# A change to a kernel

A Trainium2 kernel in Tile for eight cores. Each change is traced through the code before it is run; then its result is given, and at the end why.

## The inputs

From the reference program:

~~~python
D_MODEL = 1024
BATCH = 1
SEQ = 2048
DEPTH = 1
HEAD_DIM = 64
N_MIXERS = 4
GROUP_WIDTH = D_MODEL // N_MIXERS
N_GROUP_HEADS = GROUP_WIDTH // HEAD_DIM
MIX_WIDTH = N_MIXERS * GROUP_WIDTH
N_IN_SLICES = 13
IN_WIDTH = N_IN_SLICES * GROUP_WIDTH
DILATED_PAIRS = ((128, 1), (512, 4), (2048, 16))
ATT_BLOCK = 128
SGU_CHUNK = 128
POOL_SIZES = (2, 4, 8, 16)
POOL_CH = GROUP_WIDTH // len(POOL_SIZES)
RET_CHUNK = 128
NORM_EPS = 1e-6
kernel_name = "hymba_hybrid_dilated_sgu_pool_retention"
_drawn_inputs = setup_float32
def setup_float32(seed: int = 0) -> dict:
    key = jax.random.key(0)
    ks = jax.random.split(key, 12)
    f32 = jnp.float32
    nrm = lambda k, shape: jax.random.normal(k, shape, f32)
    return {
        "x": nrm(ks[0], (BATCH, SEQ, D_MODEL)),
        "pre_g": 1.0 + 0.05 * nrm(ks[1], (DEPTH, D_MODEL)),
        "w_in": nrm(ks[2], (DEPTH, D_MODEL, IN_WIDTH)) * D_MODEL ** -0.5,
        "sgu_g": 1.0 + 0.05 * nrm(ks[3], (DEPTH, GROUP_WIDTH)),
        "sgu_w": nrm(ks[4], (DEPTH, N_GROUP_HEADS, SGU_CHUNK, SGU_CHUNK)) * SGU_CHUNK ** -0.5,
        "sgu_b": 1.0 + 0.05 * nrm(ks[5], (DEPTH, N_GROUP_HEADS, SGU_CHUNK)),
        "pool_w": nrm(ks[6], (DEPTH, len(POOL_SIZES), POOL_CH, POOL_CH)) * POOL_CH ** -0.5,
        "pool_scale": 1.0 + 0.1 * nrm(ks[7], (DEPTH, GROUP_WIDTH)),
        "ret_g": 1.0 + 0.05 * nrm(ks[8], (DEPTH, GROUP_WIDTH)),
        "w_out": nrm(ks[9], (DEPTH, MIX_WIDTH, D_MODEL)) * MIX_WIDTH ** -0.5,
        "post_g": 1.0 + 0.05 * nrm(ks[10], (DEPTH, D_MODEL)),
    }
def setup_float32(seed=0):
    import zlib
    import numpy as np
    out = dict(_drawn_inputs(seed))
    spreads = {}
    factors = {}
    for name, (base, spread) in spreads.items():
        noise = np.random.default_rng([zlib.crc32(name.encode()), seed]).standard_normal(out[name].shape)
        drawn = base * np.exp(spread * noise) if base else spread * noise
        out[name] = __import__('jax').numpy.asarray(drawn.astype(out[name].dtype))
    for name, factor in factors.items():
        out[name] = (out[name] * factor).astype(out[name].dtype)
    return out
def setup_inputs():
    return {k: jnp.asarray(v).astype(jnp.bfloat16) for k, v in setup_float32(0).items()}
~~~

## The kernel

This version passes the check below. Parts that the changes do not touch are left out, as marked.

~~~python
from contextlib import ExitStack
import ml_dtypes
import numpy as np
import concourse.bass as bass
import concourse.tile as tile
from concourse import mybir
from concourse.masks import make_identity
from concourse.libnrt import PhysicalAddress, get_dma_mask_from_physical, logical_to_physical_core_id
ALL8 = ("core_a", "core_b", "hbm")
BF = mybir.dt.bfloat16
F32 = mybir.dt.float32
AF = mybir.ActivationFunctionType
OP = mybir.AluOpType
NEG = -1e30
EPS = 1e-6
SL = {n: i for i, n in enumerate(
    ("aq", "ak", "av", "ag", "bu", "bv", "bg", "cx", "cg", "dq", "dk", "dv", "dg"))}
# ... lines 18 to 44 left out
    for hf in range(2):
# ... lines 46 to 54 left out
def _percore():
    blocks, aug = [], []
    off = {}
    for c in range(8):
# ... lines 59 to 73 left out
        for name, u0 in (("1", -64), ("1z", 0)):
# ... lines 75 to 78 left out
            cols["cap" + name] = np.concatenate([m1[:, 0:128].T, m1[:, 128:256].T], 1)
# ... lines 80 to 84 left out
        for cc in range(c):
            co[cc] = g256 ** (c - 1 - cc)
# ... lines 87 to 107 left out
def kernel(tc: tile.TileContext, ins: dict, outs: list) -> None:
    nc = tc.nc
    groups = [list(range(8))]
    ctab, coff = _common()
    ptab, poff, atab = _percore()
    ctab_d = nc.inline_tensor(ctab, name="ctab")
    ptab_d = nc.inline_tensor(ptab, name="ptab")
    atab_d = nc.inline_tensor(atab, name="atab")
    g128 = np.exp(128 * np.log(1.0 - np.exp2(-5.0 - np.arange(4))))
    with ExitStack() as es:
        sb = es.enter_context(tc.sbuf_pool(name="sb", bufs=1))
        rot = es.enter_context(tc.sbuf_pool(name="rot", bufs=3))
# ... lines 120 to 127 stand in the diff
            return pmm.tile([128, 512], F32, tag="mm", name="mm")
        def sbank():
            return pss.tile([128, 512], F32, tag="s", name="s")
        idt = sb.tile([128, 128], BF, name="idt")
        make_identity(nc, idt[:])
        ident = idt[:]
# ... lines 134 to 137 left out
        wz = sb.tile([128, 512], BF, name="wz")
        nc.vector.memset(wz[:], 0.0)
        wps = sbank()
        def warm_up(n):
# ... lines 142 to 149 stand in the diff
        xin = ins["x"]
        load(out=xt[:, 0, :], in_=xin[0, 0:128, :])
# ... lines 152 to 161 stand in the diff
        pt = sb.tile([128, ptab.shape[2]], BF, name="pt")
        qx = sb.tile([128, 1024], BF, name="qx")
        kx = sb.tile([128, 2, 1024], BF, name="kx")
        at = atab_d[bass.ds(pid, 1), :, :].rearrange("o p f -> (o p) f")
# ... lines 166 to 168 left out
        ct = sb.tile([128, ctab.shape[1]], BF, name="ct")
        c1 = coff["zeta"][0] + coff["zeta"][1]
        load(out=ct[:, 0:c1], in_=ctab_d[:, 0:c1])
        sguw = sb.tile([128, 4, 128], BF, name="sguw")
        sgug = sb.tile([128, 256], BF, name="sgug")
        sgb = sb.tile([128, 2, 128], BF, name="sgb")
        plw = sb.tile([128, 2, 128], BF, name="plw")
# ... lines 176 to 186 stand in the diff
            load(out=sgug[:], in_=ins["sgu_g"][0, :].partition_broadcast(128))
            for g in range(4):
# ... lines 189 to 199 stand in the diff
        def Pc(k):
            o, w = poff[k]
            return pt[:, o:o + w]
        def rstd_of(dst, ms, n):
            nc.gpsimd.tensor_tensor(out=dst, in0=ms, in1=mhalf[:, 0:n], op=OP.pow)
# ... lines 205 to 214 left out
        xT = sb.tile([128, 8, 256], BF, name="xT")
        vec = sb.tile([128, 12], F32, name="vec")
        def squares(t):
            ja = rot.tile([128, 512], BF, tag="jk", name="jk")
            tc.keep_in_program_order(
                nc.scalar.activation(out=ja[:], in_=xt[:, t, 0:512], func=AF.Square, scale=1.0 / 32,
                                     accum_out=ss[:, t, 0:1]))
            jd = rot.tile([128, 512], BF, tag="pg", name="pg")
            tc.keep_in_program_order(
                nc.vector.tensor_tensor_reduce(out=jd[:], in0=xt[:, t, 512:1024], in1=xt[:, t, 512:1024],
                                               scale=1.0 / 1024, scalar=EPS, op0=OP.mult, op1=OP.add,
                                               accum_out=ss[:, t, 1:2]))
        def transposes(t):
            tps = []
            for pool, tag, k0, k1 in ((pmm, "mm", 0, 5), (pss, "s", 5, 8)):
                tp = pool.tile([128, 1024], BF, tag=tag, name="tp")
                for k in range(k0, k1):
                    tr(tp[:, (k - k0) * 128:(k - k0 + 1) * 128], xt[:, t, k * 128:(k + 1) * 128], ident)
                tps.append(tp)
            return tps
        def scale_x(t, tps):
            tc.keep_in_program_order(
                nc.vector.tensor_tensor(out=xg[:, 0:5, t * 128:(t + 1) * 128],
                                        in0=tps[0][:, 0:640].rearrange("p (k f) -> p k f", k=5),
                                        in1=vec[:, 0:5].unsqueeze(2).to_broadcast([128, 5, 128]), op=OP.mult))
            for k in range(5, 8):
                tc.keep_in_program_order(
                    nc.scalar.activation(out=xg[:, k, t * 128:(t + 1) * 128],
                                         in_=tps[1][:, (k - 5) * 128:(k - 4) * 128],
                                         func=AF.Copy, scale=vec[:, k:k + 1]))
        squares(0)
        vps = pmm.tile([128, 1024], BF, tag="mm", name="vps")
        tr(vps[:, 0:8], vec8[:], ident[0:8, 0:8])
        tc.keep_in_program_order(nc.scalar.activation(out=vec[:, 0:8], in_=vps[:, 0:8], func=AF.Copy))
# ... lines 249 to 254 left out
        nc.vector.tensor_tensor(out=ms[:], in0=ss[:, :, 0], in1=ss[:, :, 1], op=OP.add)
        rstd_of(rs[:], ms[:], 2)
        nc.vector.tensor_copy(out=rhl[:, 0, :], in_=rs[:])
        nc.vector.tensor_tensor(out=rhl[:, 1, :], in0=rs[:], in1=rhl[:, 0, :], op=OP.subtract)
        vaug = sb.tile([128, 46, 128], BF, name="vaug")
# ... lines 260 to 262 left out
        def rms_row():
            ps = sbank()
            for t in range(2):
                for i in range(2):
                    mm(ps[:, t * 128:(t + 1) * 128], lhsT=rhl[:, i, t:t + 1].to_broadcast([128, 128]), rhs=ident,
                       start=i == 0, stop=i == 1)
            nc.scalar.activation(out=RB[:], in_=ps[:, 0:256], func=AF.Copy)
        def lay_out(n, emit):
            banks = []
            for c2, ps in enumerate((bank(), sbank())):
                for k in range(8):
                    mm(ps[:, 0:256], lhsT=W[n][:, k, c2 * 128:(c2 + 1) * 128], rhs=xg[:, k, :],
                       start=k == 0, stop=k == 7)
                banks.append(ps)
            if n == "aq":
                rms_row()
            for c2, ps in enumerate(banks):
                emit(c2, [[x[64 * hp:64 * hp + 64, 0:256].rearrange("p (u b) -> p b u", b=2) for x in (ps, RB)]
                          for hp in range(2)])
        def emit_q(c2, srcs):
            for hp, (src, rb) in enumerate(srcs):
                h = 2 * c2 + hp
                nc.vector.scalar_tensor_tensor(out=sq[:, 2 * h:2 * h + 2, :], in0=src, scalar=0.125, in1=rb,
                                               op0=OP.mult, op1=OP.mult)
        def emit_kv(dt):
            def emit(c2, srcs):
                for hp, (src, rb) in enumerate(srcs):
                    nc.vector.tensor_tensor(out=dt[:, 2 * (2 * c2 + hp), :, :], in0=src, in1=rb, op=OP.mult)
                d = dt[:, 4 * c2:4 * c2 + 4, :, :].rearrange("p (h b) o u -> p h b o u", h=2)
                for o in range(2):
                    nc.scalar.activation(out=d[:, :, 1, o, :], in_=d[:, :, 0, 1 - o, :], func=AF.Copy)
# ... lines 294 to 296 left out
        rbx = RB[:].unsqueeze(1)
        def norm_x(e, k0, k1):
            tc.keep_in_program_order(e.tensor_tensor(out=xT[:, k0:k1, :], in0=xg[:, k0:k1, :],
                                                     in1=rbx.to_broadcast([128, k1 - k0, 256]), op=OP.mult))
        norm_x(nc.gpsimd, 0, 2)
        norm_x(nc.gpsimd, 2, 4)
        lay_out("ak", emit_kv(sk))
# ... lines 304 to 310 stand in the diff
                                                   rearrange="R p S f -> S p (R f)")]
            for i, (d, src) in enumerate(((kd, sk), (vd, sv))):
                incs.append(cc.remote_dma_broadcast_einops(d, src[:], remote_sem=cc.sems[1 + i],
                                                           rearrange="R p S o u -> S p o R u"))
# ... lines 315 to 321 stand in the diff
        yT = tile_of("yT", [128, 8, 256])
        def proj_ch(n):
            ps = bank()
            for c2 in range(2):
                for k in range(8):
                    mm(ps[:, c2 * 256:(c2 + 1) * 256], lhsT=W[n][:, k, c2 * 128:(c2 + 1) * 128],
                       rhs=xT[:, k, :], start=k == 0, stop=k == 7)
                    yield 131
            T["ps"] = ps
        def proj_tok(n):
            ps = bank()
            for t in range(2):
                for k in range(8):
                    mm(ps[:, t * 256:(t + 1) * 256], lhsT=xT[:, k, t * 128:(t + 1) * 128],
# ... lines 336 to 344 stand in the diff
                                 func=AF.Copy)
        def dk_tok():
            tp = pmm.tile([128, 1024], BF, tag="mm", name="tp")
            for t in range(2):
                for c2 in range(2):
                    tr(tp[:, t * 256 + c2 * 128:t * 256 + c2 * 128 + 128], T["dkT"][:, c2, t * 128:(t + 1) * 128], ident)
                    yield 66
            nc.vector.tensor_tensor(out=tile_of("dkz", [128, 2, 256])[:],
                                    in0=tp[:, 0:512].rearrange("p (t c) -> p t c", t=2),
                                    in1=C("zeta").unsqueeze(1).to_broadcast([128, 2, 256]), op=OP.mult)
        def states():
            kvp = bank()
            for t in range(2):
                for h in range(4):
                    for q in (0, 64):
                        mm(kvp[q:q + 64, t * 256 + h * 64:t * 256 + h * 64 + 64],
                           lhsT=T["dkz"][:, t, h * 64:(h + 1) * 64], rhs=T["dv"][:, t, h * 64:(h + 1) * 64],
                           start=True, stop=True)
                        yield 33
            kv0 = tile_of("kv0", [128, 256], F32)
            nc.scalar.activation(out=kv0[:], in_=kvp[:, 0:256], func=AF.Copy)
            Ssend = sb.tile([64, 256], BF, name="Ssend")
            for h in range(4):
                hs = slice(h * 64, (h + 1) * 64)
                nc.vector.scalar_tensor_tensor(out=Ssend[:, hs], in0=kv0[0:64, hs], scalar=float(g128[h]),
                                               in1=kvp[0:64, 256 + h * 64:256 + (h + 1) * 64],
                                               op0=OP.mult, op1=OP.add)
            Sall, halo = tile_of("Sall", [64, 8, 256]), tile_of("halo", [128, 256])
            with tc.collective(replica_groups=groups, shared_outs=[Sall[:], halo[:]], sems=2) as cc:
                inc2 = cc.remote_dma_broadcast_einops(halo[:], T["cx"][112:128, 1, :], remote_sem=cc.sems[1],
                                                      repeat="R p f -> S (R p) f")
                inc = cc.remote_dma_broadcast_einops(Sall[:], Ssend[:], remote_sem=cc.sems[0],
# ... lines 377 to 384 stand in the diff
        def inner():
            dqx = tile_of("dqx", [128, 2, 256])
            nc.gpsimd.tensor_tensor(
                out=dqx[:].rearrange("p c (t i) -> p c t i", t=2),
                in0=T["dqT"][:].rearrange("p c (t i) -> p c t i", t=2),
                in1=C("xi").rearrange("p (c i) -> p c i", c=2).unsqueeze(2).to_broadcast([128, 2, 2, 128]), op=OP.mult)
            innT = tile_of("innT", [128, 2, 2, 256])
            for hp in range(2):
                q = hp * 64
                ps = bank()
                for t in range(2):
                    for h2 in range(2):
                        mm(ps[:, t * 256 + h2 * 128:t * 256 + h2 * 128 + 128],
                           lhsT=T["dkT"][q:q + 64, h2, t * 128:(t + 1) * 128],
                           rhs=T["dqT"][q:q + 64, h2, t * 128:(t + 1) * 128], start=True, stop=True)
                        yield 66
                nc.vector.tensor_tensor(
                    out=innT[:, hp, :, :], in0=ps[:].rearrange("p (t f) -> p t f", t=2),
                    in1=C("decay")[:, hp * 256:(hp + 1) * 256].unsqueeze(1).to_broadcast([128, 2, 256]), op=OP.mult)
        def bv_part():
            yield from proj_tok("bv")
            ps = T["ps"]
            bvn = sb.tile([128, 2, 256], BF, name="bvn")
            st6 = sb.tile([128, 2, 6], F32, name="st6")
            mv = sb.tile([128, 2, 2], F32, name="mv")
            vare = sb.tile([128, 2], F32, name="vare")
            brs = sb.tile([128, 2], F32, name="brs")
            for t in range(2):
                nc.vector.bn_stats(out=st6[:, t, :], in_=ps[:, t * 256:(t + 1) * 256])
                nc.vector.bn_aggr(out=mv[:, t, :], in_=st6[:, t, :])
            nc.vector.tensor_scalar(out=vare[:], in0=mv[:, :, 1], scalar1=EPS, scalar2=None, op0=OP.add)
            rstd_of(brs[:], vare[:], 2)
            for t in range(2):
                nc.vector.tensor_scalar(out=bvn[:, t, :], in0=ps[:, t * 256:(t + 1) * 256], scalar1=mv[:, t, 0:1],
# ... lines 419 to 425 stand in the diff
                yield 66
# ... lines 427 to 448 stand in the diff
                q = (g % 2) * 64
                for t in range(2):
                    o = (g // 2) * 256 + t * 128
                    cs = slice(g * 64, (g + 1) * 64)
                    main = (Pc("bm0") if t == 0 else C("bm"))[:, g * 128:(g + 1) * 128]
                    mm(pl[q:q + 64, o:o + 128], lhsT=cx[:, t, cs], rhs=main, start=True, stop=False)
                    yield 66
                    prevt, tab = (halo[:, cs], Pc("bh")) if t == 0 else (cx[:, 0, cs], C("boff"))
# ... lines 457 to 473 stand in the diff
                yield 131
            prev = tile_of("prev", [128, 2, 256])
            nc.scalar.activation(out=prev[:, 0, :], in_=prevp[:, 0:256], func=AF.Copy)
            for h in range(4):
                hs = slice(h * 64, (h + 1) * 64)
# ... lines 479 to 485 stand in the diff
            for hp in range(2):
                q = hp * 64
                for t in range(2):
                    for h2 in range(2):
                        h = 2 * h2 + hp
                        mm(of_ap(t, h), lhsT=T["innT"][:, hp, t, h2 * 128:(h2 + 1) * 128],
                           rhs=T["dv"][:, t, h * 64:(h + 1) * 64], start=True, stop=False)
                        yield 33
# ... lines 494 to 537 stand in the diff
            for g0 in range(0, 46, 16):
                m = min(16, 46 - g0)
                tp = pmm.tile([128, 1024], BF, tag="mm", name="tp")
                for i in range(m):
                    tr(tp[:, i * 64:(i + 1) * 64], vsrc[g0 + i], ident[0:64, 0:64])
# ... lines 543 to 584 stand in the diff
        def keys2(kt, n, r):
            return kt[:, 0, 256 * n + r:256 * n + 256:2]
        def keys3(kt, r):
            return kt[:, 0, r:1024:8]
        mx = sb.tile([128, 24], F32, name="mx")
        def rowmax(src, mask, col, w, rows=slice(0, 128)):
# ... lines 591 to 594 left out
            nc.vector.tensor_tensor_reduce(out=so_, in0=src, in1=mask, scale=1.0, scalar=-3e38,
                                           op0=OP.add, op1=OP.max, accum_out=mx[rows, col:col + 1])
        fill(2600)
        s0 = pot.tile([128, 1024], F32, tag="OT", name="s0")
        def pass1_br1(j):
            s = s0[:, 256 * j:256 * j + 256] if j < 4 else T["s"][:, 256 * (j % 2):256 * (j % 2) + 256]
            sj = s.rearrange("p (o u) -> p o u", o=2)
            for hf in range(2):
                u0 = 128 * j + 64 * hf - 64
                o = 64 if u0 < 0 else 0
                mm(sj[64 * hf:64 * hf + 64, :, o:128], lhsT=qa[:, 128 * j + 64 * hf:128 * j + 64 * hf + 64],
                   rhs=ka[:, :, u0 + o:u0 + 128], start=True, stop=True)
            return j, sj
        def rowmax_br1(j, sj):
            mk = Pc("msk1").rearrange("p (o u) -> p o u", o=2)
            if j == 0:
                rowmax(sj[0:64, :, 64:128], mk[0:64, :, 64:128], j, 128, slice(0, 64))
                rowmax(sj[64:128], mk[64:128], j, 256, slice(64, 128))
            else:
                rowmax(sj, mk, j, 256)
        for js in (range(0, 4), (4, 5), (6, 7)):
            if js[0]:
                T["s"] = sbank()
            for x in [pass1_br1(j) for j in js]:
                rowmax_br1(*x)
            fill(300)
        for n in range(4):
            s = sbank()
            o = 0 if n > 0 else 128
            for r in range(2):
                kk = ka[:, 0, max(256 * n - 256, 0) + r:256 * n + 256:2]
                mm(s[:, r * 256 + o:r * 256 + 256], lhsT=qa[:, 256 * n + r:256 * n + 256:2], rhs=kk,
# ... lines 627 to 629 left out
            fill(650)
        for r4 in range(2):
            s = sbank()
            rs4 = range(4 * r4, 4 * r4 + 4)
            for r in rs4:
                c0 = (r % 4) * 128
                mm(s[:, c0:c0 + 128], lhsT=qa[:, r:1024:8], rhs=keys3(ka, r), start=True, stop=True)
# ... lines 637 to 639 left out
            fill(800)
        nmx = sb.tile([128, 24], BF, name="nmx")
        nc.vector.tensor_scalar(out=nmx[:], in0=mx[:], scalar1=-1.0, scalar2=None, op0=OP.mult)
        fill(900)
        OT = pot.tile([128, 2, 8, 64], F32, tag="OT", name="OT")
        mrow = sb.tile([128, 2, 8, 64], F32, name="mrow")
        den = sb.tile([128, 2, 512], BF, name="den")
        rcol = sb.tile([128, 2, 4], F32, name="rcol")
# ... lines 648 to 654 stand in the diff
        def bank3():
            return sbank()[:].rearrange("p (j x) -> p j x", x=64)
        def maxima(hf):
# ... lines 658 to 660 left out
            for j in range(8):
                mm(R[0:65, j, :], lhsT=bcol(j), rhs=ident[:, h0:h1], start=True, stop=True)
            nc.scalar.activation(out=mr, in_=R[64:65], func=AF.Copy)
            R = bank3()
            for n in range(4):
                for r in range(2):
                    mm(R[0:65, 2 * n:2 * n + 2, r:64:2], lhsT=bcol(8 + 2 * n + r),
                       rhs=ident.rearrange("p (a x) -> p a x", a=2)[:, :, 32 * hf:32 * hf + 32],
                       start=True, stop=True)
            nc.vector.tensor_tensor(out=mr, in0=R[64:65], in1=mr, op=OP.min)
            R = bank3()
            for r in range(8):
                mm(R[0:65, :, r:64:8], lhsT=bcol(16 + r),
                   rhs=ident.rearrange("p (a x) -> p a x", a=8)[:, :, 8 * hf:8 * hf + 8], start=True, stop=True)
            nc.vector.tensor_tensor(out=qx[64:65, :].rearrange("p (j x) -> p j x", x=128)[:, :, h0:h1],
                                    in0=R[64:65], in1=mr, op=OP.min)
# ... lines 677 to 694 left out
        def probs(cap, cap0, tiles):
            s = sbank()
            w = cap.shape[1]
            z = cap0 is not None
            if z:
                mm(s[:, 0:w], lhsT=ident, rhs=cap0, start=True, stop=False, skip_group_check=True)
            mm(s[:, z * w:512].rearrange("p (a b) -> p a b", b=w), lhsT=ident,
               rhs=cap.unsqueeze(1).to_broadcast([128, 512 // w - z, w]), start=not z, stop=False,
               skip_group_check=True)
            last = max(i for i, x in enumerate(tiles) if x)
            for i, x in enumerate(tiles):
                if x:
                    mm(like(s[:, i * 64:(i + 1) * 64], x[1]), lhsT=x[0], rhs=x[1], start=False, stop=i == last,
                       skip_group_check=True)
# ... lines 709 to 712 left out
        def weigh(hf, pT, tiles):
            for i, x in enumerate(tiles):
                if x:
                    mm(x[3], lhsT=vaug[:, x[2], :], rhs=like(pT[:, i * 64:(i + 1) * 64], x[3]),
                       start=hf not in begun, stop=False, skip_group_check=True)
                    begun.add(hf)
        def den_cols(hf):
            O = OT[:, hf]
            nc.scalar.activation(out=den[64:128, hf, :], in_=O[64:128].rearrange("p j x -> p (j x)"), func=AF.Copy)
            fill(700)
            cols = sbank()
            for i in range(4):
                mm(cols[:, i:i + 1], lhsT=den[64:128, hf, i * 128:(i + 1) * 128], rhs=one1[64:128, :],
# ... lines 726 to 728 left out
        def den_rows(hf):
            O = OT[:, hf]
            rb = sbank()
            for i in range(4):
                mm(rb[0:64, i * 128:(i + 1) * 128], lhsT=rcb[:, hf, i:i + 1].to_broadcast([128, 64]),
                   rhs=ident, start=True, stop=True)
# ... lines 735 to 758 stand in the diff
            waiting.append((hf, probs(*g), g[2]))
            if len(waiting) > 1:
                fill(200)
                weigh(*waiting.pop(0))
# ... lines 763 to 766 left out
        fill(400)
        weigh(*waiting.pop(0))
        fill(300)
        den_cols(1)
        fill(600)
        den_rows(1)
        fill(1e9)
# ... lines 774 to 779 left out
        HALF = (slice(0, 512), slice(512, 1024))
        def send_home(cc, t):
            for arm in tc.SwitchCoreId([mybir.EngineType.Pool, mybir.EngineType.SP], n=512):
# ... lines 783 to 785 left out
                if rank:
                    for h, cs in enumerate(HALF):
                        cc.remote_dma(every[:, t, rank, cs], fin[t][:, cs],
                                      remote_sem=cc.sems[4 * t + 2 * h + (rank >= 4)],
# ... lines 790 to 792 left out
                if t == 0:
                    cc.wait_entry_barrier(synchronizes=[every[:]])
                nc.sync.dma_start(out=ov[t][:, 0, :], in_=fin[t][:])
                for h, cs in enumerate(HALF):
                    for ranks in (range(1, 4), range(4, 8)):
                        total = 0
                        for r in ranks:
                            src = logical_to_physical_core_id(arm.logical + r, arm.node_id_4, trn_type="TRN2")
                            total += get_dma_mask_from_physical(src, home).bit_count()
# ... lines 802 to 812 stand in the diff
                nc.scalar.activation(out=jk[:], in_=pso[c2][:], func=AF.Square, scale=1.0 / 32,
                                     accum_out=fss[:, t, c2:c2 + 1])
            nc.vector.tensor_scalar(out=fms[:, t:t + 1], in0=fss[:, t, 0:1], scalar1=fss[:, t, 1:2], scalar2=EPS,
                                    op0=OP.add, op1=OP.add)
            rstd_of(frs[:, t:t + 1], fms[:, t:t + 1], 1)
            y1 = rot.tile([128, 512], BF, tag="jk", name="jk")
            nc.scalar.activation(out=y1[:], in_=pso[1][:], func=AF.Copy, scale=frs[:, t:t + 1])
            pg = rot.tile([128, 512], BF, tag="pg", name="pg")
            nc.vector.scalar_tensor_tensor(out=pg[:], in0=pso[0][:], scalar=frs[:, t:t + 1],
                                           in1=postg[:, 0:512], op0=OP.mult, op1=OP.mult)
            nc.vector.tensor_tensor(out=fin[t][:, 0:512], in0=pg[:], in1=xt[:, t, 0:512], op=OP.add)
            pg = rot.tile([128, 512], BF, tag="pg", name="pg")
# ... lines 825 to 834 stand in the diff
~~~

## The check

Each version is built for the chip and then run in the instruction-level simulator with its race detector on. The run must end, and the outputs must be finite and agree with the reference within bounds. A version can fail by a data race, a semaphore race, a deadlock, NaN or inf, wrong values, a read of memory that it has not written, or a refusal by the build. The simulator fills memory that was never written with NaN and refuses most reads of bytes that still belong to an earlier tile. Tile gives a tile its slot at its first write; tiles of one tag take their slots in the order in which the code first writes them, while other ready work may be reordered; a deadlock over slots is found when the kernel is built. The race detector takes semaphore waits and drains, with what follows from them, as order. Queue order serves between TensorE's matmuls and transposes, except in the row-tile case below; on another engine it does not order a compute instruction's write after an earlier compute instruction's read, whatever the distance. It also counts as data races, when nothing orders them, two engines on one PSUM bank and 32-partition quadrant, reads included; two matmuls from different row tiles of one tiling mode into one bank and quadrant; and two Pool instructions in which different Q7 cores both read or both write the same 16 partitions, the cores being counted from each operand's start partition. A wait on an engine's compute instruction covers its earlier compute instructions. Most reads of SBUF or PSUM bytes last written under another tensor's name are refused, padding included.

## Change 1, to the kernel above

~~~diff
--- before.py
+++ after.py
@@ -120,8 +120,9 @@
         pmm = es.enter_context(tc.psum_pool(name="pmm", bufs=3))
         pss = es.enter_context(tc.psum_pool(name="pss", bufs=3))
         pot = es.enter_context(tc.psum_pool(name="pot", bufs=1))
+        T = {}
         def mm(*args, **kw):
-            tc.keep_in_program_order(nc.tensor.matmul(*args, **kw))
+            T["mm"] = tc.keep_in_program_order(nc.tensor.matmul(*args, **kw)).ins
         def tr(*args):
             tc.keep_in_program_order(nc.tensor.transpose(*args))
         def bank():
@@ -142,8 +143,11 @@
             for _ in range(n):
                 mm(wps[:], lhsT=wz[:, 0:128], rhs=wz[:], start=True, stop=True)
         warm_up(5)
-        def load(**kw):
-            tc.keep_in_program_order(nc.sync.dma_start(**kw))
+        def load(after=False, **kw):
+            d = tc.keep_in_program_order(nc.sync.dma_start(**kw))
+            if after:
+                tc.add_manual_dep(d.ins, T["mm"].name, mybir.DependencyInfo(
+                    mybir.DependencyClass.Sync, mybir.DependencyReason.DATA), reason="load after")
         xt = sb.tile([128, 2, 1024], BF, name="xt")
         vec8 = sb.tile([8, 128], BF, name="vec8")
         vec4 = sb.tile([4, 128], BF, name="vec4")
@@ -152,10 +156,10 @@
         load(out=vec8[:], in_=ins["pre_g"][0, :].rearrange("(k p) -> k p", p=128))
         load(out=xt[:, 1, :], in_=xin[0, 128:256, :])
         W = {}
-        wbuf = [sb.tile([128, 8, 256], BF, name=f"w{i}") for i in range(4)]
-        def load_w(n, i):
+        wbuf = [sb.tile([128, 8, 256], BF, name=f"w{i}") for i in range(9)]
+        def load_w(n, i, after=False):
             W[n] = wbuf[i]
-            load(out=W[n][:],
+            load(after=after, out=W[n][:],
                  in_=ins["w_in"][0, :, SL[n] * 256:(SL[n] + 1) * 256].rearrange("(k p) c -> p k c", p=128))
         for i, n in enumerate(("aq", "ak", "av", "dk")):
             load_w(n, i)
@@ -176,11 +180,7 @@
         postg = sb.tile([128, 1024], BF, name="postg")
         wo = [sb.tile([128, 2, 1024], BF, name=f"wo{k}") for k in range(4)]
         nc.vector.memset(plw[:], 0.0)
-        def later_loads():
-            load_w("dv", 0)
-            load_w("cx", 2)
-            load(out=ct[:, c1:], in_=ctab_d[:, c1:])
-            load_w("dq", 1)
+        def small_loads():
             load(out=vec4[0:2, :], in_=ins["pool_scale"][0, :].rearrange("(k p) -> k p", p=128))
             load(out=vec4[2:4, :], in_=ins["ret_g"][0, :].rearrange("(k p) -> k p", p=128))
             load(out=sguw[:], in_=ins["sgu_w"][0].rearrange("g t s -> t g s"))
@@ -189,11 +189,9 @@
                 q = (g % 2) * 64
                 load(out=sgb[q:q + 64, g // 2, :], in_=ins["sgu_b"][0, g, :].partition_broadcast(64))
                 load(out=plw[q:q + 64, g // 2, q:q + 64], in_=ins["pool_w"][0, g])
-        def load_wo():
-            for k in range(4):
-                load(out=wo[k][:],
-                     in_=ins["w_out"][0, k * 256:(k + 1) * 256, :].rearrange("(k p) c -> p k c", p=128))
-            load(out=postg[:], in_=ins["post_g"][0, :].partition_broadcast(128))
+        def load_wo(k):
+            load(after=True, out=wo[k][:],
+                 in_=ins["w_out"][0, k * 256:(k + 1) * 256, :].rearrange("(k p) c -> p k c", p=128))
         def C(k):
             o, w = coff[k]
             return ct[:, o:o + w]
@@ -304,7 +302,8 @@
         norm_x(nc.vector, 4, 6)
         norm_x(nc.vector, 6, 8)
         lay_out("av", emit_kv(sv))
-        later_loads()
+        load_w("dv", 0)
+        load_w("cx", 2)
         kd, vd = (d.rearrange("p o (r u) -> p o r u", r=8) for d in (kx[0:64, :, :], rv[:, :, :]))
         with tc.collective(replica_groups=groups, shared_outs=[qx[0:64, :], kx[0:64, :, :], rv[:]], sems=3) as cc:
             incs = [cc.remote_dma_broadcast_einops(qx[0:64, :], sq[:], remote_sem=cc.sems[0],
@@ -315,7 +314,6 @@
             for i, d in enumerate((qx[0:64, :], kx[0:64, :, :], rv[:])):
                 cc.wait_inc(cc.sems[i], incs[i], acquire=[d], expected_ns=1500)
         tc.keep_in_program_order(nc.gpsimd.memset(vaug[:, :, 64:128], 1.0))
-        T = {}
         def tile_of(name, shape, dt=BF):
             T[name] = sb.tile(shape, dt, name=name)
             return T[name]
@@ -336,9 +334,22 @@
                        rhs=W[n][:, k, :], start=k == 0, stop=k == 7)
                     yield 131
             T["ps"] = ps
-        def gate(n):
-            yield from proj_ch(n)
-            nc.scalar.activation(out=tile_of("s" + n, [128, 512])[:], in_=T["ps"][:], func=AF.Silu)
+        def proj_t(n, t):
+            ps = bank()
+            for c2 in range(2):
+                for k in range(8):
+                    mm(ps[:, c2 * 128:(c2 + 1) * 128], lhsT=W[n][:, k, c2 * 128:(c2 + 1) * 128],
+                       rhs=xT[:, k, t * 128:(t + 1) * 128], start=k == 0, stop=k == 7)
+                    yield 66
+            T["ps"] = ps
+        def gate(n, t):
+            yield from proj_t(n, t)
+            nc.scalar.activation(out=tile_of(f"s{n}{t}", [128, 256])[:], in_=T["ps"][:, 0:256], func=AF.Silu)
+        def gate_att(t):
+            yield from proj_t("ag", t)
+            sag = tile_of(f"sag{t}", [64, 2, 256])
+            for a in range(2):
+                nc.scalar.activation(out=sag[:, a, :], in_=T["ps"][64 * a:64 * a + 64, 0:256], func=AF.Silu)
         def copy_of(n, name, proj):
             yield from proj(n)
             nc.scalar.activation(out=tile_of(name, [128, 2, 256])[:].rearrange("p a b -> p (a b)"), in_=T["ps"][:],
@@ -377,8 +388,9 @@
                                                      repeat="R p f -> S p R f")
                 cc.wait_inc(cc.sems[1], inc2, acquire=[halo[:]], expected_ns=1500)
                 cc.wait_inc(cc.sems[0], inc, acquire=[Sall[:]], expected_ns=1500)
-            Sc = tile_of("Sc", [64, 8, 256])
-            nc.gpsimd.tensor_tensor(
+        def scale_states():
+            Sall, Sc = T["Sall"], tile_of("Sc", [64, 8, 256])
+            nc.vector.tensor_tensor(
                 out=Sc[:].rearrange("p r (h e) -> p (r h) e", h=4),
                 in0=Sall[:].rearrange("p r (h e) -> p (r h) e", h=4),
                 in1=Pc("coef")[0:64, :].unsqueeze(2).to_broadcast([64, 32, 64]), op=OP.mult)
@@ -419,7 +431,7 @@
                                         scalar2=brs[:, t:t + 1], op0=OP.subtract, op1=OP.mult)
             nc.gpsimd.tensor_tensor(out=tile_of("bvg", [128, 2, 256])[:], in0=bvn[:],
                                     in1=sgug[:].unsqueeze(1).to_broadcast([128, 2, 256]), op=OP.mult)
-        def bu_part():
+        def sgu_w():
             tp = pmm.tile([128, 1024], BF, tag="mm", name="tp")
             for g in range(4):
                 tr(tp[:, g * 128:(g + 1) * 128], sguw[:, g, :], ident)
@@ -427,22 +439,25 @@
             nc.vector.tensor_tensor(out=tile_of("swT", [128, 4, 128])[:],
                                     in0=tp[:, 0:512].rearrange("p (g t) -> p g t", g=4),
                                     in1=C("triu").unsqueeze(1).to_broadcast([128, 4, 128]), op=OP.mult)
-            yield from proj_ch("bu")
-            nc.vector.tensor_tensor(out=tile_of("ub", [128, 512])[:], in0=T["ps"][:], in1=T["sbg"][:], op=OP.mult)
-        def sgu_mix():
+        def bu_part(t):
+            yield from proj_t("bu", t)
+            nc.vector.tensor_tensor(out=tile_of(f"ub{t}", [128, 256])[:], in0=T["ps"][:, 0:256],
+                                    in1=T[f"sbg{t}"][:], op=OP.mult)
+        def tok(t):
+            return slice(t * 128, (t + 1) * 128)
+        def sgu_mix(t):
             mix = bank()
-            mm(mix[:].rearrange("p (c t f) -> p c t f", c=2, t=2), lhsT=ident,
-               rhs=sgb[:].unsqueeze(2).to_broadcast([128, 2, 2, 128]), start=True, stop=False, skip_group_check=True)
-            yield 263
+            mm(mix[:, 0:256].rearrange("p (c f) -> p c f", c=2), lhsT=ident, rhs=sgb[:], start=True, stop=False,
+               skip_group_check=True)
+            yield 131
             for g in range(4):
                 q = (g % 2) * 64
-                for t in range(2):
-                    o = (g // 2) * 256 + t * 128
-                    mm(mix[q:q + 64, o:o + 128], lhsT=T["bvg"][:, t, g * 64:(g + 1) * 64], rhs=T["swT"][:, g, :],
-                       start=False, stop=g == 3 and t == 1, skip_group_check=True)
-                    yield 66
-            nc.vector.tensor_tensor(out=yT[:, 2:4, :].rearrange("p a b -> p (a b)"), in0=mix[:], in1=T["ub"][:],
-                                    op=OP.mult)
+                o = (g // 2) * 128
+                mm(mix[q:q + 64, o:o + 128], lhsT=T["bvg"][:, t, g * 64:(g + 1) * 64], rhs=T["swT"][:, g, :],
+                   start=False, stop=g == 3, skip_group_check=True)
+                yield 66
+            nc.vector.tensor_tensor(out=yT[:, 2:4, tok(t)], in0=mix[:, 0:256].rearrange("p (c f) -> p c f", c=2),
+                                    in1=T[f"ub{t}"][:].rearrange("p (c f) -> p c f", c=2), op=OP.mult)
         def pooling():
             pl, cx, halo = bank(), T["cx"], T["halo"]
             for g in range(4):
@@ -457,17 +472,19 @@
                     mm(pl[q:q + 64, o:o + 16], lhsT=prevt, rhs=tab[:, g * 16:(g + 1) * 16], start=False, stop=True)
                     yield 25
             nc.scalar.activation(out=tile_of("plT", [128, 512])[:], in_=pl[:], func=AF.Copy)
-        def pool_out():
+        def pool_out(t):
             py = bank()
             for c2 in range(2):
-                mm(py[:, c2 * 256:(c2 + 1) * 256], lhsT=plw[:, c2, :], rhs=T["plT"][:, c2 * 256:(c2 + 1) * 256],
-                   start=True, stop=True)
-                yield 131
+                mm(py[:, c2 * 128:(c2 + 1) * 128], lhsT=plw[:, c2, :],
+                   rhs=T["plT"][:, c2 * 256 + t * 128:c2 * 256 + t * 128 + 128], start=True, stop=True)
+                yield 66
             for c2 in range(2):
-                nc.vector.scalar_tensor_tensor(out=yT[:, 4 + c2, :], in0=py[:, c2 * 256:(c2 + 1) * 256],
-                                               scalar=vec[:, 8 + c2:9 + c2], in1=T["scg"][:, c2 * 256:(c2 + 1) * 256],
+                nc.vector.scalar_tensor_tensor(out=yT[:, 4 + c2, tok(t)], in0=py[:, c2 * 128:(c2 + 1) * 128],
+                                               scalar=vec[:, 8 + c2:9 + c2],
+                                               in1=T[f"scg{t}"][:, c2 * 128:(c2 + 1) * 128],
                                                op0=OP.mult, op1=OP.mult)
         def cross_state():
+            scale_states()
             prevp = bank()
             for r in range(8):
                 mm(prevp[:, 0:256], lhsT=C("ident2")[0:64, :], rhs=T["Sc"][:, r, :], start=r == 0, stop=r == 7)
@@ -479,7 +496,7 @@
                 nc.vector.scalar_tensor_tensor(out=prev[:, 1, hs], in0=prevp[:, hs], scalar=float(g128[h]),
                                                in1=T["kv0"][:, hs], op0=OP.mult, op1=OP.add)
         def retain():
-            ofs = [sbank(), sbank()]
+            ofs = [bank(), bank()]
             def of_ap(t, h):
                 o = t * 128 + (h // 2) * 64
                 return ofs[h % 2][:, o:o + 64]
@@ -494,44 +511,41 @@
                         mm(of_ap(t, h), lhsT=T["dqx"][q:q + 64, h2, t * 128:(t + 1) * 128],
                            rhs=T["prev"][q:q + 64, t, h * 64:(h + 1) * 64], start=False, stop=True)
                         yield 33
+            of = tile_of("of", [128, 8, 64], F32)
+            for hp in range(2):
+                nc.scalar.activation(out=of[:, hp:8:2, :], in_=ofs[hp][:, 0:256].rearrange("p (i e) -> p i e", e=64),
+                                     func=AF.Copy)
             rst = sb.tile([128, 8, 6], F32, name="rst")
             rmv = sb.tile([128, 8, 2], F32, name="rmv")
             rva = sb.tile([128, 8], F32, name="rva")
             rrs = sb.tile([128, 8], F32, name="rrs")
-            rnb = sb.tile([128, 8], F32, name="rnb")
-            on = tile_of("on", [128, 512])
             for i in range(8):
-                nc.vector.bn_stats(out=rst[:, i, :], in_=of_ap(i // 4, i % 4))
+                nc.vector.bn_stats(out=rst[:, i, :], in_=of[:, i, :])
                 nc.vector.bn_aggr(out=rmv[:, i, :], in_=rst[:, i, :])
             nc.vector.tensor_scalar(out=rva[:], in0=rmv[:, :, 1], scalar1=EPS, scalar2=None, op0=OP.add)
             rstd_of(rrs[:], rva[:], 8)
-            nc.vector.scalar_tensor_tensor(out=rnb[:], in0=rmv[:, :, 0], scalar=-1.0, in1=rrs[:],
-                                           op0=OP.mult, op1=OP.mult)
-            for i in range(8):
-                if i % 2 == 0:
-                    nc.vector.tensor_scalar(out=on[:, i * 64:(i + 1) * 64], in0=of_ap(i // 4, i % 4),
-                                            scalar1=rmv[:, i, 0:1], scalar2=rrs[:, i:i + 1],
-                                            op0=OP.subtract, op1=OP.mult)
-                else:
-                    nc.scalar.activation(out=on[:, i * 64:(i + 1) * 64], in_=of_ap(i // 4, i % 4), func=AF.Identity,
-                                         bias=rnb[:, i:i + 1], scale=rrs[:, i:i + 1])
-        def ret_out():
+            on = tile_of("on", [128, 8, 64])
+            nc.vector.tensor_tensor(out=of[:], in0=of[:], in1=rmv[:, :, 0].unsqueeze(2).to_broadcast([128, 8, 64]),
+                                    op=OP.subtract)
+            nc.vector.tensor_tensor(out=on[:], in0=of[:], in1=rrs[:].unsqueeze(2).to_broadcast([128, 8, 64]),
+                                    op=OP.mult)
+        def ret_out(t):
             tp = pmm.tile([128, 1024], BF, tag="mm", name="tp")
-            for t in range(2):
-                for c2 in range(2):
-                    tr(tp[:, c2 * 256 + t * 128:c2 * 256 + t * 128 + 128],
-                       T["on"][:, t * 256 + c2 * 128:t * 256 + c2 * 128 + 128], ident)
-                    yield 66
+            on = T["on"][:].rearrange("p i e -> p (i e)")
             for c2 in range(2):
-                nc.vector.scalar_tensor_tensor(out=yT[:, 6 + c2, :], in0=tp[:, c2 * 256:(c2 + 1) * 256],
+                tr(tp[:, c2 * 128:c2 * 128 + 128], on[:, t * 256 + c2 * 128:t * 256 + c2 * 128 + 128], ident)
+                yield 66
+            for c2 in range(2):
+                nc.vector.scalar_tensor_tensor(out=yT[:, 6 + c2, tok(t)], in0=tp[:, c2 * 128:(c2 + 1) * 128],
                                                scalar=vec[:, 10 + c2:11 + c2],
-                                               in1=T["sdg"][:, c2 * 256:(c2 + 1) * 256], op0=OP.mult, op1=OP.mult)
+                                               in1=T[f"sdg{t}"][:, c2 * 128:(c2 + 1) * 128], op0=OP.mult, op1=OP.mult)
         def late_vecs():
             vps = pmm.tile([128, 1024], BF, tag="mm", name="vps")
             tr(vps[:, 0:4], vec4[:], ident[0:4, 0:4])
             yield 60
             nc.scalar.activation(out=vec[:, 8:12], in_=vps[:, 0:4], func=AF.Copy)
         def v_tiles():
+            tp = None
             vsrc = [keys2(rv, n, r) for n in range(4) for r in range(2)]
             vsrc += [keys3(rv, r) for r in range(8)]
             vsrc += [keys1(rv, kb, o) for kb in range(15) for o in range(2)]
@@ -543,42 +557,64 @@
                     yield 33
                 nc.scalar.activation(out=vaug[:, g0:g0 + m, 0:64],
                                      in_=tp[:, 0:64 * m].rearrange("p (i d) -> p i d", d=64), func=AF.Copy)
+        def mixed(a, b):
+            for x in a:
+                yield x
+                y = next(b, None)
+                if y is not None:
+                    yield y
         def pieces():
             yield from copy_of("dk", "dkT", proj_ch)
+            load(after=True, out=ct[:, c1:], in_=ctab_d[:, c1:])
             load_w("bv", 3)
             yield from copy_of("dv", "dv", proj_tok)
-            load_w("dg", 0)
+            load_w("dq", 1, after=True)
+            small_loads()
             yield from dk_tok()
-            yield from v_tiles()
             yield from copy_of("cx", "cx", proj_tok)
-            load_w("cg", 2)
-            load_wo()
+            load_w("ag", 4, after=True)
             yield from states()
-            yield from copy_of("dq", "dqT", proj_ch)
-            load_w("bg", 1)
-            yield from bv_part()
-            load_w("bu", 3)
+            vt = v_tiles()
+            yield from mixed(bv_part(), vt)
+            load_w("dg", 5, after=True)
+            yield from mixed(copy_of("dq", "dqT", proj_ch), vt)
+            load_w("cg", 6, after=True)
+            yield from vt
+            T["vaug"] = True
+            yield from sgu_w()
+            yield from late_vecs()
             yield from inner()
-            yield from late_vecs()
+            load_w("bg", 7, after=True)
             yield from cross_state()
-            yield from gate("dg")
-            load_w("ag", 0)
+            load_w("bu", 8, after=True)
+            yield from pooling()
+            load_wo(0)
+            load_wo(3)
             yield from retain()
-            yield from gate("cg")
-            yield from pooling()
-            yield from gate("bg")
-            yield from bu_part()
-            yield from ret_out()
-            yield from pool_out()
-            yield from gate("ag")
-            yield from sgu_mix()
+            load_wo(2)
+            load_wo(1)
+            load(out=postg[:], in_=ins["post_g"][0, :].partition_broadcast(128))
+            for t in range(2):
+                yield from gate_att(t)
+                yield from gate("dg", t)
+                yield from ret_out(t)
+                yield from gate("cg", t)
+                yield from pool_out(t)
+                yield from gate("bg", t)
+                yield from bu_part(t)
+                yield from sgu_mix(t)
+                yield None
         work = pieces()
         def fill(ns):
-            while ns > 0:
+            while ns > 0 and "stopped" not in T:
                 took = next(work, None)
                 if took is None:
+                    T["stopped"] = True
                     return
                 ns -= took
+        def need(key):
+            while key not in T:
+                next(work)
         qa, ka = qx[0:69, :], kx[0:69, :, :]
         def keys1(kt, kb, o):
             return kt[:, o, 64 * kb:64 * kb + 128]
@@ -648,7 +684,7 @@
         rcb = sb.tile([128, 2, 4], BF, name="rcb")
         rec = sb.tile([64, 2, 512], F32, name="rec")
         so = [sb.tile([64, 8, 64], BF, name=f"so{hf}") for hf in range(2)]
-        ro = [sb.tile([128, 8, 64], BF, name=f"ro{hf}") for hf in range(2)]
+        ro = [sb.tile([64, 8, 64], BF, name=f"ro{hf}") for hf in range(2)]
         qb = qa.rearrange("p (j x) -> p j x", x=128)
         def bcol(c):
             return nmx[:, c:c + 1].to_broadcast([128, 65])
@@ -735,24 +771,22 @@
             nc.scalar.activation(out=rec[:, hf, :], in_=rb[0:64, :], func=AF.Copy)
             nc.vector.tensor_tensor(out=so[hf][:].rearrange("p j x -> p (j x)"),
                                     in0=O[0:64].rearrange("p j x -> p (j x)"), in1=rec[:, hf, :], op=OP.mult)
-            with tc.collective(replica_groups=groups, shared_outs=[ro[hf][0:64, :, :]], sems=1) as cc:
-                inc = cc.remote_dma_broadcast_einops(ro[hf][0:64, :, :], so[hf][:], remote_sem=cc.sems[0],
+            with tc.collective(replica_groups=groups, shared_outs=[ro[hf][:]], sems=1) as cc:
+                inc = cc.remote_dma_broadcast_einops(ro[hf][:], so[hf][:], remote_sem=cc.sems[0],
                                                      rearrange="R p S u -> S p R u")
-                cc.wait_inc(cc.sems[0], inc, acquire=[ro[hf][0:64, :, :]], expected_ns=1500)
+                cc.wait_inc(cc.sems[0], inc, acquire=[ro[hf][:]], expected_ns=1500)
         def att_gate(hf):
             rov = ro[hf][:].rearrange("p (c a b) u -> p c a b u", c=2, a=2)
-            nc.scalar.activation(out=rov[64:128, :, 0, :, :].rearrange("p c b u -> p c (b u)"),
-                                 in_=rov[0:64, :, 1, :, :].rearrange("p c b u -> p c (b u)"), func=AF.Copy)
-            for c2 in range(2):
+            sag = T[f"sag{hf}"][:].rearrange("p a (c u b) -> p a c b u", c=2, b=2)
+            for a in range(2):
                 nc.vector.tensor_tensor(
-                    out=yT[:, c2, 128 * hf:128 * hf + 128].rearrange("p (u b) -> p b u", b=2),
-                    in0=rov[:, c2, 0, :, :],
-                    in1=T["sag"][:, c2 * 256 + 128 * hf:c2 * 256 + 128 * hf + 128].rearrange("p (u b) -> p b u", b=2),
-                    op=OP.mult)
+                    out=yT[64 * a:64 * a + 64, 0:2, tok(hf)].rearrange("p c (u b) -> p c b u", b=2),
+                    in0=rov[:, :, a], in1=sag[:, a], op=OP.mult)
         maxima(0)
         fill(700)
         maxima(1)
         fill(900)
+        need("vaug")
         todo = [(hf, g) for hf in range(2) for g in groups_of(hf)]
         waiting = []
         for i, (hf, g) in enumerate(todo):
@@ -802,11 +836,11 @@
                         part = every[:, t, ranks[0]:ranks[-1] + 1, cs]
                         cc.wait_inc(cc.sems[4 * t + 2 * h + (ranks[0] >= 4)], total, acquire=[part])
                         nc.sync.dma_start(out=ov[t][:, ranks[0]:ranks[-1] + 1, cs], in_=part)
-        def project(pso, t, ks):
+        def project(pso, t):
             for c2 in range(2):
-                for k in ks:
+                for k in (0, 1, 6, 7, 4, 5, 2, 3):
                     mm(pso[c2][:], lhsT=yT[:, k, t * 128:(t + 1) * 128],
-                       rhs=wo[k // 2][:, k % 2, c2 * 512:(c2 + 1) * 512], start=k == 2, stop=k == 1)
+                       rhs=wo[k // 2][:, k % 2, c2 * 512:(c2 + 1) * 512], start=k == 0, stop=k == 3)
         def finish_rows(cc, pso, t):
             for c2 in range(2):
                 jk = rot.tile([128, 512], BF, tag="jk", name="jk")
@@ -825,10 +859,11 @@
             nc.vector.tensor_tensor(out=pg[:], in0=y1[:], in1=postg[:, 512:1024], op=OP.mult)
             nc.vector.tensor_tensor(out=fin[t][:, 512:1024], in0=pg[:], in1=xt[:, t, 512:1024], op=OP.add)
             send_home(cc, t)
-        att_gate(0)
-        att_gate(1)
-        pso = [[bank(), bank()], [sbank(), sbank()]]
         with tc.collective(replica_groups=groups, shared_outs=[every[:]], sems=8) as cc:
             for t in range(2):
-                project(pso[t], t, (2, 3, 4, 5, 6, 7, 0, 1))
-                finish_rows(cc, pso[t], t)
+                att_gate(t)
+                pso = [sbank(), sbank()]
+                project(pso, t)
+                finish_rows(cc, pso, t)
+                T.pop("stopped", None)
+                fill(1e9)
~~~

### Trace

1. The hunks, in order.
 - `T = {}` moves ahead of `mm`, and `mm` stores its last instruction in `T["mm"]`.
 - `load` gains `after`, a Sync edge to that matmul.
 - `wbuf` goes from 4 to 9 tiles of [128, 8, 256] BF; `load_w` and `load_wo(k)` take the edge. `later_loads` is dissolved into `small_loads` and single calls.
 - `gate` becomes per-row-block: `proj_t`, `gate`, `gate_att`, `bu_part`, `sgu_mix`, `pool_out` and `ret_out` take `t`.
 - `scale_states` moves from Pool to Vector and into `cross_state`.
 - `retain` takes tag "mm" banks and copies to a new F32 tile `of`.
 - `v_tiles` is interleaved by `mixed`; `pieces` is reordered and yields None per block. `fill` stops on None, and `need` is new.
 - `ro` has 64 partitions and `att_gate` is rewritten.
 - `project` and the tail loop run per `t`, with `fill(1e9)` inside the collective.

2. The load edge. `tc.add_manual_dep(d.ins, T["mm"].name, ...)` ties a DMA to a matmul traced before it. Can the in-order SP queue and PE block each other? The first edge is `load(after=True, out=ct[:, c1:]...)`, reached after the 16 dk matmuls, so it names the last of them. That matmul needs `W["dk"]` (buffer 3) and `xT`, both from loads earlier on SP. The second edge, `load_w("dq", 1, after=True)`, names the last dv matmul; dv was loaded before the pieces began. The last, `load_wo(1)`, names a matmul of `retain`, whose operands descend from dq, dv, dk and the state exchange, all loaded earlier. Every edge points backward in program order, so no cycle arises if the first argument is the waiting side. The argument order fits "load after".

3. Buffer reuse in `wbuf`. dv takes 0 (aq), cx takes 2 (av), dq takes 1 (ak), bv takes 3 (dk). Each load stands after the last matmul on the old contents: `load_w("dv", 0)` and `load_w("cx", 2)` follow `lay_out("av", ...)`, and `load_w("bv", 3)` follows the dk copy. ag, dg, cg, bg and bu use 4 to 8, new. Each load precedes its projection in program order. Closed.

4. Do readers of the moved loads come later? `dk_tok` reads `C("zeta")`, inside `ct[:, 0:c1]`, loaded early. triu, xi, decay, ident2, bm and boff are read after the first piece. Main-line users of `ct` begin after `fill(2600)`; 16 yields of 131 make 2096, so the seventeenth `next` traces the `ct` load inside that fill. `small_loads` (sgug, sgb, vec4, sguw, plw) stands before `bv_part`, `sgu_w`, `late_vecs` and `pool_out`. Closed.

5. `mixed`. In `bv_part` it alternates 16 matmuls with 16 v transposes. `T["ps"]` is set only by the projection, and `v_tiles` never writes it. Tag "mm" slots: bv takes one, the first v tile the second, dq the third, and the second v tile needs one of them released, bv's or the first v tile's. The release of bv's needs the bn_stats, rstd and tensor_scalar chain on Vector and Pool, which needs no later PE instruction. No slot cycle.
 The rest of `vt` is drained by `yield from vt`, then `T["vaug"] = True`. `need("vaug")` runs before the first `weigh`, so all 46 tiles of `vaug` are traced first.

6. `fill` and None. No nested generator yields None, since `mixed` drops it. The first None follows the `t = 0` group. Fills from there return at once through `"stopped" not in T`. If it was not reached earlier, the `fill(1e9)` after `den_rows(1)` reaches it. Tail, `t = 0`: `att_gate(0)` reads `sag0`, made before the None. After `finish_rows`, `T.pop` and `fill(1e9)` make the block 1 tiles. At `t = 1`, `att_gate(1)` finds `sag1`. The last fill exhausts the generator and returns. `T["s"]` collides with no tile key.

7. `retain`. Both banks are tag "mm", two of three slots; nothing else takes that tag meanwhile, since main-line code uses `sbank`. The copy for hp = 1 writes `of[:, 1:8:2, :]`, i = 1, 3, 5, 7, from columns 0, 64, 128, 192. Under `of_ap(i // 4, i % 4)` these are (t0,h1), (t0,h3), (t1,h1), (t1,h3) at 0, 64, 128, 192 of bank 1. They match. Each start matmul is followed by its dqx partner before the next start, so the bank-wide clearing of written bits (the Trainium skill's PSUM page) loses no open sum. Subtract then multiply gives the old normalization, and `ret_out(t)` reads `on` at t*256 + c2*128, the same i order.

8. Per-block projections. `proj_t` writes columns c2*128 for 128 tokens; its second group starts after the first has ended. `sgu_mix(t)` seeds 256 columns with one identity matmul of `sgb`, then adds g at `(g // 2) * 128` with start=False. The seed set the bits on all these columns, so the adds accumulate. `ub{t}` and `sbg{t}` share the layout; bg is gated before bu. `pool_out` reads `plT` at c2*256 + t*128, right for its layout.

9. `att_gate`. `sag` is [64, 2, 256], filled from PSUM partitions 64a by ScalarE. `rov[:, :, a]` is [64, 2, 2, 64], and `sag[:, a]` and the output view have the same shape. Rank 4c + 2a + b goes to channel block c, half a, parity b, as before. Do the two SBUF inputs start in different quadrants, the hang the Trainium skill's VectorE page describes? Both start at partition 0; only the output starts at 64. Closed. The 64-partition `ro` is fully written by the broadcast.

10. `scale_states` on Vector: `Sall` and `pt` both start at partition 0, and the read follows the `wait_inc` with `acquire=[Sall[:]]`. `pooling` reads `halo` after its acquire too. The order of collectives is unchanged: `states` precedes `vaug`, hence both `den_rows`.

11. `project`: order 0, 1, 6, 7, 4, 5, 2, 3 with start at 0 and stop at 3. All eight yT slabs of `tok(t)` are written first. pso takes two "s" slots; t = 1 takes the third and one freed by the t = 0 readers. Work for t = 1 before its `finish_rows` uses PE, ScalarE and Vector only, so a home core's waits on Pool and SP from `send_home` cannot hold it up. Other cores need nothing from the home core's block 1.

12. Space. `wbuf` adds 5 × 4 KiB = 20 KiB, `of` 2 KiB, `sag` 1 KiB. The printed tiles come to somewhere near 200 KiB if `every` is 32 KiB in SBUF, against about 208 KiB usable. Table widths, `every` and further `rot` tags are left out, so the total cannot be formed; this stays the main doubt.

13. Weighing. No ordering, index or slot fault was found. The riskiest new access is the read of `vaug` in `weigh` after the interleaving, closed by `need("vaug")`. Second is block 1 work behind `send_home`, closed by the pop followed by `fill(1e9)`. A refusal for space ranks first among remaining risks, then the edge direction. The forecast is a pass.

Verdict before the run: it passes the check (chance of passing: 80 in 100).

### Result

The version passed the check.

## Why change 1 passed

A near version read memory that it had not written, or went out of bounds:

~~~text
concourse.bass_interp.WorkerFailure: Worker process crashed during simulation: 1 (exit code 1), 2 (exit code 1), 3 (exit code 1), 4 (exit code 1), 5 (exit code 1), 6 (exit code 1), 7 (exit code 1), 8 (exit code 1)
Worker 1 raised RuntimeError: Attempt to read data for sbuf tensor vaug_220 (id: 48) accessed memory that's partially uninitialized
(The other workers' errors are in this exception's `raised`, and on stderr.)
~~~

From that version to this one:

~~~diff
--- before.py
+++ after.py
@@ -581,4 +581,5 @@
             load_w("cg", 6, after=True)
             yield from vt
+            T["vaug"] = True
             yield from sgu_w()
             yield from late_vecs()
@@ -612,4 +613,7 @@
                     return
                 ns -= took
+        def need(key):
+            while key not in T:
+                next(work)
         qa, ka = qx[0:69, :], kx[0:69, :, :]
         def keys1(kt, kb, o):
@@ -783,4 +787,5 @@
         maxima(1)
         fill(900)
+        need("vaug")
         todo = [(hf, g) for hf in range(2) for g in groups_of(hf)]
         waiting = []
~~~

The weak point is `vaug`. Its first 64 columns are written by `v_tiles`, which runs only as far as the `fill` calls pull `work`, while `weigh` reads `lhsT=vaug[:, x[2], :]` on the main line. `need("vaug")`, placed before `todo`, keeps drawing pieces until `T["vaug"] = True`, which follows `yield from vt`; all 46 tiles are therefore traced before any `weigh`.

The near version lacked the flag, the function and the call. The printed costs up to the end of `vt` are five projections of 2096, plus 264, 528, 528, 528 and 462: 12790. The printed fills up to and including the first `fill(200)` sum to 10400, and 14 overshoots of at most 131 reach only 12234. Tiles 16 to 45 are written only past 12790 - 462 = 12328, so the first `weigh` is traced before them, unless a left-out line fills more. Which tiles that `weigh` reads is not printed; the message shows that some read of `vaug` came too early.

A read traced before its write gets no dependency on it. `tc.keep_in_program_order(nc.gpsimd.memset(vaug[:, :, 64:128], 1.0))` had written only the upper columns, which fits "partially uninitialized". The deciding rule is the simulator's refusal of unwritten memory, shown by the message; the order of tracing comes from the code.

On a chip. No chip run of this version is shown, and a pass in the simulator leaves that open.

The trace in hindsight. The forecast was right. Step 5 decided it with `need("vaug")`, though it did not count the fill budget that makes the call necessary. Step 2 guessed the argument order of `add_manual_dep`, and "names a matmul of `retain`" assumed that no main-line matmul is traced in between, which the fill budgets were not counted to show. Step 11's "waits on Pool" is also a guess: by default `cc.wait_inc` executes nothing, and the engine of `wait_entry_barrier` is not printed. Step 12's "near 200 KiB" rested on left-out sizes. The pass settles the space doubt and shows no deadlock from the load edges.

To carry over. When a buffer's writers move into a generator drained by time budgets, add up the yielded costs against the fills before its first reader, and look for a call that forces the writers to be traced first.
